# A change to a kernel

A Trainium2 kernel in Tile. Each change is traced through the code before it is run; then its result is given, and at the end why.

## The inputs

From the reference program:

~~~python
D_MODEL = 1024
BATCH = 1
SEQ = 128
DEPTH = 2
DEC_BATCH = 1
DEC_SEQ = 512
PAST_LEN = 256
GRID_W = 64
HEAD_DIM = 64
N_Q_HEADS = 8
N_KV_HEADS = 2
GQA_GROUP = N_Q_HEADS // N_KV_HEADS
ATTN_W = N_Q_HEADS * HEAD_DIM
KV_W = N_KV_HEADS * HEAD_DIM
ROPE_AXIS_PAIRS = HEAD_DIM // 4
ROPE_THETA = 10000.0
Q_BLOCK = 128
SSM_W = D_MODEL // 2
SSM_GROUP = 16
N_SSM_GROUPS = SSM_W // SSM_GROUP
STATE_P = 64
DT_MIN = 1e-3
DT_MAX = 1e-1
FOURIER_W = D_MODEL // 2
FOURIER_GROUPS = 4
FOURIER_GW = FOURIER_W // FOURIER_GROUPS
N_BRANCH = 3
D_IN = ATTN_W + 2 * KV_W + SSM_W + FOURIER_W + N_BRANCH * D_MODEL
SPLITS = [ATTN_W, ATTN_W + KV_W, ATTN_W + 2 * KV_W, ATTN_W + 2 * KV_W + SSM_W,
          ATTN_W + 2 * KV_W + SSM_W + FOURIER_W]
D_FF = ((8 * D_MODEL // 3 + 127) // 128) * 128
CONV_W = 3
EPS = 1e-6
ALPHA = (2 * DEPTH) ** 0.25
BETA = (8 * DEPTH) ** -0.25
kernel_name = "hybrid_diffusion_prefix_trunk_step"
~~~

The reference program's inputs, by name, type and shape:

~~~text
x_prompt: float32 [1, 128, 1024]
x_sample: float32 [1, 512, 1024]
c: float32 [1, 1024]
cache_k: float32 [1, 2, 256, 2, 64]
cache_v: float32 [1, 2, 256, 2, 64]
state_ssm: float32 [1, 2, 2, 32, 64, 2]
c_ctx: float32 [1024]
w_ada: float32 [2, 1024, 6144]
b_ada: float32 [2, 6144]
w_in: float32 [2, 1024, 4864]
q_norm_g: float32 [2, 64]
k_norm_g: float32 [2, 64]
ssm_a_re: float32 [2, 2, 32, 64]
ssm_a_im: float32 [2, 2, 32, 64]
ssm_log_dt: float32 [2, 2, 32]
ssm_b_re: float32 [2, 2, 32, 64, 16]
ssm_b_im: float32 [2, 2, 32, 64, 16]
ssm_c_re: float32 [2, 2, 32, 16, 64]
ssm_c_im: float32 [2, 2, 32, 16, 64]
ssm_d: float32 [2, 512]
w_glu: float32 [2, 512, 512]
b_glu: float32 [2, 512]
w_br_attn: float32 [2, 512, 1024]
w_br_ssm: float32 [2, 512, 1024]
w_br_four: float32 [2, 512, 1024]
w_out: float32 [2, 1024, 1024]
ln1_g: float32 [2, 1024]
ln1_b: float32 [2, 1024]
w_up: float32 [2, 1024, 5632]
conv_w: float32 [2, 3, 5632]
conv_b: float32 [2, 5632]
w_down: float32 [2, 2816, 1024]
ln2_g: float32 [2, 1024]
ln2_b: float32 [2, 1024]
~~~

## The kernel

This version passes the check below. Parts that the changes do not touch are left out, as marked.

~~~python
import math
from contextlib import ExitStack
import numpy as np
import concourse.bass as bass
import concourse.tile as tile
from concourse import mybir
from concourse._compat import with_exitstack
F32 = mybir.dt.float32
F32R = mybir.dt.float32r
I32 = mybir.dt.int32
AF = mybir.ActivationFunctionType
OP = mybir.AluOpType
AX = mybir.AxisListType
PSUM = bass.MemoryType.PSUM
DRAM = bass.MemoryType.DRAM
P = 128
NL = 2
D = 1024
KT = 8
NTOK = 640
HW = (256, 384)
HS = (slice(0, 256), slice(256, 640))
HB = (0, 256, 640)
NPR = 128
NFF = 22
ALPHA = (2 * NL) ** 0.25
EPS = 1e-6
SEG = {0: [(0, 128, 0), (128, 256, 1)], 1: [(0, 384, 1)]}
NCH = 80
VP = 65
class Trunk:
    def __init__(self, ctx, tc, ins, outs):
        self.ctx, self.tc, self.nc = ctx, tc, tc.nc
        self.i, self.o = ins, outs
        tp = tc.tile_pool
        self.const = ctx.enter_context(tp(name="const", bufs=1))
        self.wp = ctx.enter_context(tp(name="wp", bufs=1))
        self.main = ctx.enter_context(tp(name="main", bufs=1))
        self.small = ctx.enter_context(tp(name="small", bufs=1))
# ... lines 40 to 54 stand in the diff
        self.mmx = n
        def off():
            self.mmx = 0
        st.callback(off)
        return st
    def ld(self, dst, src):
        return self.nc.sync.dma_start(dst, src)
    def split(self, h, l, src):
        nc = self.nc
        nc.scalar.copy(h, src)
        nc.vector.tensor_tensor(l, src, h.bitcast(F32), OP.subtract)
    def wunit(self, src, n=1024):
        raw = self.wp.tile([P, 1024], F32, name="wraw", tag="wraw", bufs=3)
        self.ld(raw[:, :n], src)
        h = self.wp.tile([P, 1024], F32R, name="wh", tag="wh", bufs=4)
        l = self.wp.tile([P, 1024], F32R, name="wl", tag="wl", bufs=4)
        self.split(h[:, :n], l[:, :n], raw[:, :n])
        return h, l
    def mm3(self, ps, pairs):
        mm = self.nc.tensor.matmul
        n = len(pairs)
        for j, (wh, wl, xh, xl) in enumerate(pairs):
# ... lines 77 to 79 left out
    def stream(self, tiles, operand, consume, lag):
        loaded = {}
        n = len(tiles)
        def go(j, half):
            key, src, width, offs = tiles[j]
            if src not in loaded:
                loaded[src] = self.wunit(self.usrc(src), width)
            h, l = loaded[src]
            pairs = []
# ... lines 89 to 100 stand in the diff
        name, idx = src
        ap = self.i[name]
# ... lines 103 to 109 stand in the diff
        nc.vector.tensor_scalar(out.bitcast(I32), a.bitcast(I32), -1.0, float(0x5F3759DF), op0=OP.mult, op1=OP.add)
        nc.vector.tensor_scalar(a, v, -0.5, None, op0=OP.mult)
        for _ in range(iters):
            nc.vector.tensor_tensor(b, out, out, OP.mult)
            nc.vector.tensor_tensor(b, b, a, OP.mult)
            nc.vector.scalar_tensor_tensor(out, b, 1.5, out, OP.add, OP.mult)
    def constants(self):
        nc, c = self.nc, self.const
        self.ident = c.tile([P, P], F32, name="ident")
        self.ld(self.ident, self.i["ident"])
        self.ones = c.tile([P, P], F32, name="ones")
        nc.vector.memset(self.ones, 1.0 / D)
        self.x0 = None
    def silu_c(self):
        nc, s = self.nc, self.small
        cv = s.tile([P, KT, 2], F32, name="cv")
        self.ld(cv, self.i["cvec"])
        t = s.tile([P, KT, 2], F32, name="cvt")
        nc.scalar.activation(t, cv, AF.Tanh, scale=0.5)
# ... lines 129 to 133 left out
        for l in range(NL):
            self.mod.append(s.tile([P, 6, KT, 2], F32, name=f"mod{l}"))
            b = s.tile([P, 6, KT], F32, name=f"bada{l}")
            self.ld(b, self.i["b_ada"][l])
            self.bada.append(b)
        self.adar = s.tile([P, 256], F32, name="adar")
# ... lines 140 to 155 stand in the diff
        src = pt[:, :256].rearrange("p (h j q) -> p h j q", h=2, j=4)
# ... lines 157 to 162 stand in the diff
        return t
    def derive_u(self, l):
        nc, s, m = self.nc, self.small, self.mod[l]
        sc = s.tile([P, KT, 2], F32, name=f"su{l}")
# ... lines 167 to 189 left out
    def modsplit(self, src, half, sc, sh, dt, uh, ul):
        nc = self.nc
        t = self.main.tile([P, 384], F32, name="ut", tag="ut", bufs=2)[:, :HW[half]]
        for a, b, v in SEG[half]:
            nc.scalar.activation(uh[:, dt, a:b], src[:, a:b], AF.Identity, bias=sh[:, dt, v:v + 1], scale=sc[:, dt, v:v + 1])
            nc.vector.tensor_scalar(t[:, a:b], src[:, a:b], sc[:, dt, v:v + 1], sh[:, dt, v:v + 1], op0=OP.mult, op1=OP.add)
        nc.vector.tensor_tensor(ul[:, dt], t, uh[:, dt].bitcast(F32), OP.subtract)
    def utiles(self):
        t = {}
        for half in range(2):
# ... lines 200 to 243 stand in the diff
        s = self.small
        p = self.prep
# ... lines 246 to 248 left out
        with tc.tile_pool(name="zoh", bufs=1, side="right") as z:
# ... lines 250 to 351 left out
    def ssm_prep(self, l):
# ... lines 353 to 357 left out
        gl = slice(l * 32, (l + 1) * 32)
        with tc.tile_pool(name=f"prep{l}", bufs=1, side="right") as z, tc.tile_pool(name=f"prps{l}", bufs=1, space=PSUM, side="right") as zp:
            raw = {}
            for n in ("b_re", "b_im", "c_re", "c_im"):
                raw[n] = z.tile([P, 32, 16], F32, name=n)
                self.ld(raw[n], self.i[n][l])
            br, bi, cr, ci = (raw[n] for n in ("b_re", "b_im", "c_re", "c_im"))
# ... lines 365 to 376 left out
            t1 = z.tile([P, 32, 16], F32, name="pt1")
            f = [self.fzero[:, ri, gl].unsqueeze(2).broadcast_to((P, 32, 16)) for ri in range(2)]
            for ri, (x, y, op) in enumerate(((br, bi, OP.subtract), (bi, br, OP.add))):
                V.tensor_tensor(t1, f[0], x, OP.mult)
                V.tensor_tensor(bb[:, ri, :32], f[1], y, OP.mult)
                V.tensor_tensor(bb[:, ri, :32], t1, bb[:, ri, :32], op)
            for d in range(2):
                r = slice(64 * d, 64 * d + 64)
# ... lines 385 to 391 stand in the diff
                def lb(tab):
                    return tab[:, gg].unsqueeze(3).broadcast_to(shp)
                def nb(x):
                    return x[:, gs].unsqueeze(2).broadcast_to(shp)
                def prod(tab, out, ri, a, b, op):
                    ta = z.tile([P, 4, 8, 16], F32, name="pa", tag="pa", bufs=2)
# ... lines 398 to 407 left out
                for hh in range(2):
                    pt = zp.tile([P, 512], F32, name="ptp", tag="ptp", bufs=2)
# ... lines 410 to 438 left out
        for ch in range(8):
# ... lines 440 to 452 left out
        gl = slice(l * 32, (l + 1) * 32)
# ... lines 454 to 466 left out
    def ssm_out(self, l, z, zp, V, U, yd):
        nc = self.nc
        fw, bw = slice(0, 64), slice(64, 128)
        for hf in range(2):
            Y = z.tile([P, 16, NCH], F32, name="Yh", tag="Yh", bufs=1)
            for c4 in range(4):
# ... lines 473 to 485 left out
                for t in range(8):
                    src = pd[g0:g0 + 4, :, (7 - t) * 16:(7 - t) * 16 + P].rearrange("g n q -> n g q")
# ... lines 488 to 504 left out
    def layer(self, l):
        nc, tc = self.nc, self.tc
        st = ExitStack()
        u = self.u
        i = self.i
        sd = self.dram.tile([512, 8, NCH], F32, name=f"sd{l}")
        yd = self.dram.tile([512, 8, NCH], F32, name=f"yd{l}")
        td = self.dram.tile([24, P, NTOK], F32, name=f"td{l}")
        def uop(half, kt, key):
            return u[half, "h"][:, kt], u[half, "l"][:, kt]
# ... lines 515 to 520 stand in the diff
        sre = {}
        def take_s(ct, half, ps):
            if half == 0:
                sre[ct] = z.tile([P, 8, NCH], F32, name="sre", tag="sre", bufs=2)
            nc.scalar.copy(sre[ct][:, :, HB[half] // 8:HB[half + 1] // 8], ps.rearrange("p (c t) -> p t c", t=8))
            if half == 1:
                self.ld(sd[ct * P:(ct + 1) * P], sre[ct])
        self.stream([wz(j) for j in range(4)], uop, take_s, 1)
        U = z.tile([P, 32, NCH], F32, name="U")
        for t in range(8):
            self.ld(U[t * 16:(t + 1) * 16], sd[:, t, :].rearrange("(g n) c -> n g c", n=16))
        X = self.main.tile([P, 5248], F32, name="Vst", tag="X", bufs=1)
        V = X.rearrange("p (s q) -> p s q", q=64)
# ... lines 534 to 566 stand in the diff
            src = yb[:, ct, :, HB[half] // 8:HB[half + 1] // 8].rearrange("p t c -> p c t")
            t3 = t.rearrange("p (c t) -> p c t", t=8)
            nc.vector.scalar_tensor_tensor(t3, t3, 1.0, src, OP.add, OP.mult)
            nc.scalar.activation(sh[half][:, ct], t, AF.Copy, scale=0.25)
            nc.vector.scalar_tensor_tensor(sl[half][:, ct], t, 0.25, sh[half][:, ct].bitcast(F32), OP.mult, OP.subtract)
# ... lines 572 to 583 stand in the diff
                if first:
                    nc.vector.scalar_tensor_tensor(acc, t, 1.0, ps, OP.add, OP.mult)
# ... lines 586 to 588 left out
                if last:
                    self.split(mh[half, "h"][:, dt], mh[half, "l"][:, dt], acc)
            self.stream([(dt, ("w_br", (l, bi, dt // 2)), 1024, [(dt % 2) * 512 + kt * P for kt in range(4)]) for dt in range(8)],
                        operand, take, 1)
# ... lines 593 to 606 stand in the diff
        self.ln[l] = self.lnp(l)
        g1, g2, a2, c2 = self.derive(l)
        r = self.main.tile([P, 5248], F32, name="rt", tag="X", bufs=1)
        rh = [r[:, KT * HB[h]:KT * HB[h + 1]].rearrange("p (k t) -> p k t", k=KT) for h in range(2)]
# ... lines 611 to 617 stand in the diff
                x = rh[half][:, dt, a:b]
                nc.vector.scalar_tensor_tensor(x, ps[:, a:b], g[:, dt, v:v + 1], x, OP.mult, OP.add)
        def take_out(dt, half, ps):
            resid(dt, half, ps, g1)
            self.ln_add(lst, half, rh[half], dt)
            if dt == KT - 1:
                if not u2:
                    u2.update(self.utiles())
                self.ln_finish(lst[half], rh[half], half, a2, c2, self.ln[l][:, 0], self.ln[l][:, 1], u2)
        self.stream([(dt, ("w_out", (l, dt)), 1024, [kt * P for kt in range(8)]) for dt in range(8)],
                    lambda half, kt, key: (mh[half, "h"][:, kt], mh[half, "l"][:, kt]), take_out, 2)
# ... lines 629 to 637 stand in the diff
            nc.gpsimd.tensor_scalar(r[:, dt], r[:, dt], g[:, dt:dt + 1], b[:, dt:dt + 1], op0=OP.mult, op1=OP.add)
        if out is not None:
            self.ld(out[:, :, HS[half]], r)
    def fourier(self, l, uop, wz, fh, fl):
        nc, tc = self.nc, self.tc
        with tc.tile_pool(name=f"fou{l}", bufs=1, side="right") as z, tc.tile_pool(name=f"foup{l}", bufs=1, space=PSUM, side="right") as zp:
            fT = z.tile([P, 4, NTOK], F32, name="fT")
            def take_f(j, half, ps):
                nc.scalar.copy(fT[:, j - 4, HS[half]], ps)
            self.stream([wz(4 + j) for j in range(4)], uop, take_f, 1)
            cd = z.tile([P, 256], F32, name="cd")
            self.ld(cd, self.i["dft_c"])
            lp = z.tile([P, 2, P], F32, name="lp")
            self.ld(lp, self.i["dft_p"])
            ls = z.tile([P, 4, 2, 258], F32, name="ls")
            self.ld(ls, self.i["dft_s"])
            for g in range(4):
                ab = z.tile([P, 5, 256], F32, name="ab", tag="ab", bufs=2)
                for tt in range(5):
                    ps = zp.tile([P, 512], F32, name="psa", tag="psa", bufs=3)
                    nc.tensor.matmul(ps[:, :256], fT[:, g, tt * P:(tt + 1) * P], cd, start=True, stop=True)
                    nc.scalar.copy(ab[:, tt], ps[:, :256])
                f = z.tile([P, NTOK], F32, name="fo", tag="fo", bufs=2)
                ps = zp.tile([P, 512], F32, name="psp", tag="psa", bufs=3)
                for q in range(2):
                    nc.tensor.matmul(ps[:, :P], ab[:, 0, q * P:(q + 1) * P], lp[:, q], start=q == 0, stop=q == 1)
                nc.scalar.copy(f[:, :P], ps[:, :P])
                pq = []
                for q in range(2):
                    ps = zp.tile([P, 512], F32, name="psq", tag="psa", bufs=3)
                    for kt in range(4):
                        nc.tensor.matmul(ps[:, :258], ab[:, 1 + kt, q * P:(q + 1) * P], ls[:, kt, q], start=kt == 0, stop=kt == 3)
                    pq.append(ps)
                qs = z.tile([P, 258], F32, name="qs", tag="qs", bufs=2)
                nc.scalar.copy(qs, pq[1][:, :258])
                nc.vector.tensor_tensor(f[:, P:P + 257], pq[0][:, :257], qs[:, :257], OP.add)
# ... lines 674 to 680 stand in the diff
        def lhs(tt, n, kt):
# ... lines 682 to 804 stand in the diff
        nb = 1 if nk == 1 else 2
        S = zp.tile([P, 2, 512], F32, name="S", tag="S", bufs=2)
        for b in range(nb):
            k0 = 0 if nk == 1 else P + b * 384
            for hl in range(2):
                nc.tensor.matmul(S[:, b, :w], q, kt[:, hl, k0:k0 + w], start=hl == 0, stop=hl == 1)
        sv = S[:, :nb, :w]
        st = z.tile([P, 4], F32, name="st", tag="st", bufs=4)
        nc.vector.tensor_reduce(st[:, 0:1], sv, AX.XY, OP.max)
        nc.vector.tensor_scalar(st[:, 1:2], st[:, 0:1], -0.125, None, op0=OP.mult)
        p = z.tile([P, 768], F32, name="prob", tag="prob", bufs=2)
        pv = p[:, :nb * w].rearrange("p (b w) -> p b w", b=nb)
        nc.scalar.activation(pv, sv, AF.Exp, bias=st[:, 1:2], scale=0.125, accum_out=st[:, 2:3])
        nc.vector.reciprocal(st[:, 3:4], st[:, 2:3])
# ... lines 819 to 825 stand in the diff
    def ffn(self, l, u2, rh, resid, g2):
        nc, tc = self.nc, self.tc
# ... lines 828 to 837 stand in the diff
                pst, act = {}, {}
                def take_up(j, half, ps):
# ... lines 840 to 842 left out
                    A, B = pst.pop((j, 0)), pst.pop((j, 1))
# ... lines 844 to 896 left out
        return ap
    def run(self, layers=NL):
# ... lines 899 to 926 stand in the diff
@with_exitstack
def trunk_kernel(ctx, tc, ins, outs, layers=NL):
    Trunk(ctx, tc, ins, outs).run(layers)
OUTS = {
    "y": (P, KT, NTOK),
    "k": (NL, P, P),
# ... lines 933 to 935 left out
def _layout(a):
    f = np.float32
    A = {k: np.asarray(v) for k, v in a.items()}
# ... lines 939 to 945 left out
    def units(w, n):
# ... lines 947 to 961 left out
    t1 = np.repeat(c, 2, axis=1)
    t2 = np.stack([-s, s], -1).reshape(n, 64)
    r["rope"] = np.stack([t1, t2], 0).reshape(2, 4, P, 64).transpose(2, 0, 1, 3).astype(f)
    for nm, src in (("ck", "cache_k"), ("cv", "cache_v")):
# ... lines 966 to 971 left out
    for nm in ("b_re", "b_im"):
        r[nm] = A["ssm_" + nm].transpose(0, 1, 3, 2, 4).reshape(NL, P, 32, 16)
    for nm in ("c_re", "c_im"):
# ... lines 975 to 991 left out
    cv = np.concatenate([A["conv_w"], A["conv_b"][:, None]], 1).reshape(NL, 4, 2, NFF, P)
# ... lines 993 to 1003 left out
def _collect(res):
    y = res["y"].transpose(1, 0, 2).reshape(D, NTOK).T
    yp = np.ascontiguousarray(y[:NPR])[None]
# ... lines 1007 to 1011 left out
def kernel(**inputs):
    import concourse.bacc as _bacc
    import concourse.tile as _tile
# ... lines 1015 to 1017 left out
    for name, a in _layout(inputs).items():
        arrays[f"in_{name}_dram"] = a
# ... lines 1020 to 1026 stand in the diff
~~~

## The check

Each version is built for the chip and then run in the instruction-level simulator with its race detector on. The run must end, and the outputs must be finite and agree with the reference within bounds. A version can fail by a data race, a semaphore race, a deadlock, NaN or inf, wrong values, a read of memory that it has not written, or a refusal by the build. The simulator fills memory that was never written with NaN and refuses most reads of bytes that still belong to an earlier tile. Tile gives a tile its slot at its first write; tiles of one tag take their slots in the order in which the code first writes them, while other ready work may be reordered; a deadlock over slots is found when the kernel is built.

## Change 1, to the kernel above

~~~diff
--- before.py
+++ after.py
@@ -40,15 +40,12 @@
         self.ps = ctx.enter_context(tp(name="ps", bufs=1, space=PSUM))
         self.dram = ctx.enter_context(tp(name="scr", bufs=1, space=DRAM))
         self.engs = [self.nc.vector, self.nc.gpsimd]
-    def psum(self, tag, shape=(P, 512), pool=None, bufs=None):
-        b = {"sd": 1}.get(tag, bufs)
-        return (pool or self.ps).tile(list(shape), F32, name="ps_" + tag, tag=tag, bufs=b)
-    def mmbank(self):
+    def mmbank(self, nm):
         k = self.mmi % (2 + self.mmx)
         self.mmi += 1
         if k < 2:
-            return self.ps.tile([P, 512], F32, name="ps_mm", tag="mm", bufs=2)
-        return self.mmpool.tile([P, 512], F32, name="ps_mx", tag="mx", bufs=self.mmx)
+            return self.ps.tile([P, 512], F32, name="mm_" + nm, tag="mm", bufs=2)
+        return self.mmpool.tile([P, 512], F32, name="mm_" + nm, tag="mx", bufs=self.mmx)
     def mmextra(self, n):
         st = ExitStack()
         self.mmpool = st.enter_context(self.tc.tile_pool(name=f"mmx{self.mmi}", bufs=1, space=PSUM))
@@ -89,12 +86,13 @@
             for kt, o in enumerate(offs):
                 xh, xl = operand(half, kt, key)
                 pairs.append((h[:, o:o + P], l[:, o:o + P], xh, xl))
-            ps = self.mmbank()
+            ps = self.mmbank(src[0])
             self.mm3(ps[:, :HW[half]], pairs)
             consume(key, half, ps[:, :HW[half]])
         for j in range(n + lag):
             if j < n:
                 go(j, 0)
+            self.fill()
             if j >= lag:
                 go(j - lag, 1)
     def usrc(self, src):
@@ -103,7 +101,7 @@
         for k in idx:
             ap = ap[k]
         return ap
-    def rsqrt(self, out, v, tmp, shape_n, iters=3):
+    def rsqrt(self, out, v, tmp, iters=3):
         nc = self.nc
         a, b = tmp
         nc.vector.tensor_scalar(a.bitcast(I32), v.bitcast(I32), 1, None, op0=OP.logical_shift_right)
@@ -140,16 +138,17 @@
         nc.vector.memset(self.adar, 0.0)
     def ada(self, l, vec):
         nc = self.nc
-        ps = self.psum("sd")
+        ps = self.adp.tile([P, 512], F32, name="adps", tag="ad", bufs=1)
         for kt in range(KT):
             raw = self.wp.tile([P, 1024], F32, name="araw", tag="wraw", bufs=3)
             self.ld(raw, self.i["w_ada"][l][vec][kt])
             for j in range(4):
                 nc.tensor.matmul(ps[32 * j:32 * j + 2, :256], self.cs[:, kt, :], raw[:, 256 * j:256 * (j + 1)],
                                  start=kt == 0, stop=kt == KT - 1, tile_position=(0, 32 * j))
+            yield
         for j in range(4):
             nc.scalar.copy(self.adar[32 * j:32 * j + 2, :], ps[32 * j:32 * j + 2, :256])
-        pt = self.psum("sd")
+        pt = self.adp.tile([P, 512], F32, name="adpt", tag="ad", bufs=1)
         for h in range(2):
             nc.tensor.transpose(pt[:, h * P:(h + 1) * P], self.adar[:, h * P:(h + 1) * P], self.ident)
         m = self.mod[l][:, vec]
@@ -157,6 +156,19 @@
         for v in range(2):
             nc.vector.tensor_tensor(m[:, :, v].rearrange("p (j h) -> p h j", h=2), src[:, :, :, v],
                                     self.bada[l][:, vec].rearrange("p (j h) -> p h j", h=2), OP.add)
+        yield
+    def fill(self, n=1):
+        while n and self.fillers:
+            if next(self.fillers[0], "end") == "end":
+                self.fillers.pop(0)
+            else:
+                n -= 1
+    def adpool(self, names):
+        st = ExitStack()
+        self.adp = st.enter_context(self.tc.tile_pool(name=f"adp{self.mmi}", bufs=1, space=PSUM))
+        self.fillers = [self.ada(l, v) for l, v in names]
+        st.callback(lambda: self.fill(1 << 30))
+        return st
     def lnp(self, l):
         t = self.small.tile([P, 4, KT], F32, name=f"lnp{l}")
         self.ld(t, self.i["lnp"][l])
@@ -200,44 +212,53 @@
             for n in ("h", "l"):
                 t[half, n] = self.main.tile([P, KT, HW[half]], F32R, name=f"u{n}{half}", tag=f"U{half}", bufs=2)
         return t
-    def ln_begin(self):
-        return {}
+    def shift(self, r):
+        nc = self.nc
+        n = r.shape[2]
+        s = self.main.tile([P, 384], F32, name="shs", tag="lns", bufs=3)[:, :n]
+        nc.gpsimd.tensor_tensor(s, r[:, 0], r[:, 1], OP.add)
+        for dt in range(2, KT):
+            nc.gpsimd.tensor_tensor(s, s, r[:, dt], OP.add)
+        ps = self.mmbank("shift")
+        nc.tensor.matmul(ps[:, :n], self.ones, s, start=True, stop=True)
+        for dt in range(KT):
+            nc.vector.tensor_tensor(r[:, dt], r[:, dt], ps[:, :n], OP.subtract)
     def ln_add(self, st, half, r, dt):
         nc = self.nc
-        if dt == 1:
-            s = st[half] = self.main.tile([P, 384], F32, name="lns", tag="lns", bufs=2)[:, :HW[half]]
-            nc.vector.tensor_tensor(s, r[:, 0], r[:, 1], OP.add)
-        elif dt > 1:
-            s = st[half]
-            nc.vector.tensor_tensor(s, s, r[:, dt], OP.add)
-    def ln_half(self, st, r):
+        n = HW[half]
+        sq = self.main.tile([P, 384], F32, name="lnsq", tag="lnsq", bufs=2)[:, :n]
+        eng = nc.gpsimd if dt < 6 else nc.vector
+        if dt == 0:
+            st[half] = [self.main.tile([P, 384], F32, name=f"ln{x}", tag="lns", bufs=3)[:, :n] for x in "sq"]
+            s, q = st[half]
+            nc.scalar.activation(q, r[:, 0], AF.Square)
+            return
+        s, q = st[half]
+        nc.scalar.activation(sq, r[:, dt], AF.Square)
+        eng.tensor_tensor(s, r[:, 0] if dt == 1 else s, r[:, dt], OP.add)
+        eng.tensor_tensor(q, q, sq, OP.add)
+    def ln_half(self, st, n):
         nc, m = self.nc, self.main
-        nt = r.shape[2] // P
-        n = nt * P
-        ps = self.psum("sd")
-        nc.tensor.matmul(ps[:, :n], self.ones, st, start=True, stop=True)
-        q = m.tile([P, 384], F32, name="lnq", tag="lns", bufs=2)[:, :n]
-        for dt in range(KT):
-            nc.vector.tensor_tensor(r[:, dt], r[:, dt], ps[:, :n], OP.subtract)
-            sq = m.tile([P, 384], F32, name="lnsq", tag="lnsq", bufs=2)[:, :n]
-            nc.scalar.activation(sq, r[:, dt], AF.Square)
-            if dt == 0:
-                q0 = sq
-            elif dt == 1:
-                nc.vector.tensor_tensor(q, q0, sq, OP.add)
-            else:
-                nc.vector.tensor_tensor(q, q, sq, OP.add)
-        pv = self.psum("sd")
-        for j in range(nt):
-            nc.tensor.matmul(pv[:, j:j + 1], q[:, j * P:(j + 1) * P], self.ones[:, 0:1], start=True, stop=True)
-        w = m.tile([P, 4, 4], F32, name="lnw", tag="lnw", bufs=2)
-        v, rs, t1, t2 = (w[:, k, :nt] for k in range(4))
-        nc.vector.tensor_scalar(v, pv[:, :nt], EPS / ALPHA ** 2, None, op0=OP.add)
-        self.rsqrt(rs, v, (t1, t2), 3)
-        pr = self.psum("sd")
-        for j in range(nt):
-            nc.tensor.matmul(pr[:, j * P:(j + 1) * P], w[:, 1, j:j + 1].broadcast_to((P, P)), self.ident, start=True, stop=True)
-        return pr
+        s, q = st
+        nt = n // P
+        pv = self.mmbank("lnv")
+        for k, x in enumerate((s, q)):
+            for j in range(nt):
+                nc.tensor.matmul(pv[:, 4 * k + j:4 * k + j + 1], x[:, j * P:(j + 1) * P], self.ones[:, 0:1], start=True, stop=True)
+        w = m.tile([P, 6, 4], F32, name="lnw", tag="lnw", bufs=2)
+        mu, v, rs, t1, t2, nm = (w[:, k, :nt] for k in range(6))
+        nc.vector.tensor_copy(mu, pv[:, :nt])
+        nc.vector.tensor_tensor(t1, mu, mu, OP.mult)
+        nc.vector.scalar_tensor_tensor(v, pv[:, 4:4 + nt], EPS / ALPHA ** 2, t1, OP.add, OP.subtract)
+        self.rsqrt(rs, v, (t1, t2))
+        nc.vector.tensor_tensor(nm, mu, rs, OP.mult)
+        out = []
+        for x in (2, 5):
+            pr = self.mmbank("lnb")
+            for j in range(nt):
+                nc.tensor.matmul(pr[:, j * P:(j + 1) * P], w[:, x, j:j + 1].broadcast_to((P, P)), self.ident, start=True, stop=True)
+            out.append(pr[:, :n])
+        return out
     def ssm_scalars(self):
         nc, tc = self.nc, self.tc
         G = NL * 32
@@ -385,7 +406,7 @@
                 V.tensor_copy(bz[r, d], bb[r])
             for ch in range(8):
                 g0 = ch * 4
-                eng = self.engs[ch % 2]
+                eng = self.engs[int(ch % 4 == 3)]
                 gs = slice(g0, g0 + 4)
                 gg = slice(l * 32 + g0, l * 32 + g0 + 4)
                 shp = (P, 4, 8, 16)
@@ -515,6 +536,7 @@
         def wz(j):
             return (j, ("wz", (l, j)), 1024, [kt * P for kt in range(8)])
         mx = self.mmextra(2)
+        ad = self.adpool([(0, v) for v in (2, 3, 4, 5)] if l == 0 else [])
         s1 = ExitStack()
         z = s1.enter_context(tc.tile_pool(name=f"ssm{l}", bufs=1, side="right"))
         zp = s1.enter_context(tc.tile_pool(name=f"ssmp{l}", bufs=1, space=PSUM, side="right"))
@@ -534,33 +556,33 @@
         self.ssm_scan(l, z, zp, V, U)
         self.ssm_out(l, z, zp, V, U, yd)
         s1.close()
+        gt = {}
+        def take_gate(j, half, ps):
+            if half == 0:
+                gt[j] = self.main.tile([P, NTOK], F32, name="gt", tag="gt", bufs=3)
+            nc.scalar.activation(gt[j][:, HS[half]], ps, AF.Tanh, scale=0.5)
+            if half == 1:
+                self.ld(td[j - 8], gt[j])
+        self.stream([wz(16 + j) for j in range(16)], uop, take_gate, 1)
         br = st.enter_context(tc.tile_pool(name=f"br{l}", bufs=1, side="right"))
+        def brtiles(nm):
+            return [br.tile([P, 4, HW[h]], F32R, name=f"{nm}{h}", tag=f"BR{h}", bufs=3) for h in range(2)]
         s1 = ExitStack()
         z = s1.enter_context(tc.tile_pool(name=f"glu{l}", bufs=1, side="right"))
         yb = z.tile([P, 4, 8, NCH], F32, name="yb")
         for ct in range(4):
             self.ld(yb[:, ct], yd[ct * P:(ct + 1) * P])
-        gh = [br.tile([P, 4, HW[h]], F32R, name=f"gh{h}", tag=f"BR{h}", bufs=3) for h in range(2)]
-        glo = [br.tile([P, 4, HW[h]], F32R, name=f"gl{h}", tag=f"BR{h}", bufs=3) for h in range(2)]
+        gh, glo = ([z.tile([P, 4, HW[h]], F32R, name=f"{n}{h}") for h in range(2)] for n in ("gh", "gl"))
         for half in range(2):
             for ct in range(4):
                 src = yb[:, ct, :, HB[half] // 8:HB[half + 1] // 8].rearrange("p t c -> p c t")
                 h = gh[half][:, ct].rearrange("p (c t) -> p c t", t=8)
                 nc.scalar.copy(h, src)
                 nc.vector.tensor_tensor(glo[half][:, ct].rearrange("p (c t) -> p c t", t=8), src, h.bitcast(F32), OP.subtract)
-        gt = {}
-        def take_gate(j, half, ps):
-            if half == 0:
-                gt[j] = self.main.tile([P, NTOK], F32, name="gt", tag="gt", bufs=2)
-            nc.scalar.activation(gt[j][:, HS[half]], ps, AF.Tanh, scale=0.5)
-            if half == 1:
-                self.ld(td[j - 8], gt[j])
-        self.stream([wz(8 + j) for j in range(24)], uop, take_gate, 1)
         bg = self.small.tile([P, 4], F32, name=f"bg{l}")
         self.ld(bg, i["b_glu"][l])
         nc.vector.tensor_scalar(bg, bg, 0.5, None, op0=OP.mult)
-        sh = [br.tile([P, 4, HW[h]], F32R, name=f"sh{h}", tag=f"BR{h}", bufs=3) for h in range(2)]
-        sl = [br.tile([P, 4, HW[h]], F32R, name=f"sl{h}", tag=f"BR{h}", bufs=3) for h in range(2)]
+        sh, sl = brtiles("sh"), brtiles("sl")
         def take_glu(ct, half, ps):
             t = z.tile([P, 384], F32, name="glut", tag="glut", bufs=2)[:, :HW[half]]
             nc.scalar.activation(t, ps, AF.Tanh, scale=0.25, bias=bg[:, ct:ct + 1])
@@ -572,12 +594,19 @@
         self.stream([(ct, ("w_glu", (l, ct // 2)), 1024, [(ct % 2) * 512 + kt * P for kt in range(4)]) for ct in range(4)],
                     lambda half, kt, key: (gh[half][:, kt], glo[half][:, kt]), take_glu, 1)
         s1.close()
+        fh, fl = brtiles("fh"), brtiles("fl")
+        self.fourier(l, uop, wz, fh, fl)
+        z = st.enter_context(tc.tile_pool(name=f"att{l}", bufs=1, side="right"))
+        QT, KTt, vt = self.qkv(l, z)
+        self.stream([wz(8 + j) for j in range(8)], uop, take_gate, 1)
+        ad.close()
+        mx.close()
         m = {}
         def branch(bi, first, last, operand, mh=None):
             tl = {}
             def take(dt, half, ps):
                 if half == 0:
-                    tl[dt] = self.main.tile([P, NTOK], F32, name="tl", tag="tl", bufs=2)
+                    tl[dt] = self.main.tile([P, NTOK], F32, name="tl", tag="gt", bufs=3)
                     self.ld(tl[dt], td[bi * 8 + dt])
                 t = tl[dt][:, HS[half]]
                 acc = m["t"][:, dt, HS[half]]
@@ -593,14 +622,9 @@
         xm = self.main.tile([P, 5248], F32, name="mt", tag="X", bufs=1)
         m["t"] = xm[:, :5120].rearrange("p (k t) -> p k t", t=NTOK)
         branch(1, True, False, lambda half, kt, key: (sh[half][:, kt], sl[half][:, kt]))
-        fh = [br.tile([P, 4, HW[h]], F32R, name=f"fh{h}", tag=f"BR{h}", bufs=3) for h in range(2)]
-        fl = [br.tile([P, 4, HW[h]], F32R, name=f"fl{h}", tag=f"BR{h}", bufs=3) for h in range(2)]
-        self.fourier(l, uop, wz, fh, fl)
-        mx.close()
         branch(2, False, False, lambda half, kt, key: (fh[half][:, kt], fl[half][:, kt]))
-        ah = [br.tile([P, 4, HW[h]], F32R, name=f"ah{h}", tag=f"BR{h}", bufs=3) for h in range(2)]
-        al = [br.tile([P, 4, HW[h]], F32R, name=f"al{h}", tag=f"BR{h}", bufs=3) for h in range(2)]
-        self.attention(l, ah, al)
+        ah, al = brtiles("ah"), brtiles("al")
+        self.attention(l, QT, KTt, vt, ah, al)
         mh = self.utiles()
         branch(0, False, True, lambda half, kt, key: (ah[half][:, kt], al[half][:, kt]), mh)
         st.close()
@@ -611,7 +635,9 @@
         xsrc = self.i["xt"] if l == 0 else self.xd
         for half in range(2):
             self.ld(rh[half], xsrc[:, :, HS[half]])
-        lst = self.ln_begin()
+        for half in range(2):
+            self.shift(rh[half])
+        lst = {}
         u2 = {}
         def resid(dt, half, ps, g):
             for a, b, v in SEG[half]:
@@ -629,9 +655,10 @@
         self.ffn(l, u2, rh, resid, g2)
     def ln_finish(self, s, r, half, a, c, g, b, u, out=None):
         nc = self.nc
-        pr = self.ln_half(s, r)
+        pr, pn = self.ln_half(s, HW[half])
         for dt in range(KT):
-            nc.vector.tensor_tensor(r[:, dt], r[:, dt], pr[:, :HW[half]], OP.mult)
+            nc.vector.tensor_tensor(r[:, dt], r[:, dt], pr, OP.mult)
+            nc.vector.tensor_tensor(r[:, dt], r[:, dt], pn, OP.subtract)
             if u is not None:
                 self.modsplit(r[:, dt], half, a, c, dt, u[half, "h"], u[half, "l"])
         for dt in range(KT):
@@ -674,7 +701,7 @@
                 nc.vector.tensor_tensor(f[:, P + 257:][:, ::-1], pq[0][:, 1:256], qs[:, 1:256], OP.subtract)
                 for half in range(2):
                     self.split(fh[half][:, g], fl[half][:, g], f[:, HS[half]])
-    def attention(self, l, ah, al):
+    def qkv(self, l, z):
         nc, tc, i = self.nc, self.tc, self.i
         V = nc.vector
         u = self.u
@@ -682,123 +709,124 @@
             half = int(tt >= 2)
             a = tt * P - HB[half]
             return u[half, n][:, kt, a:a + P]
-        with tc.tile_pool(name=f"att{l}", bufs=1, side="right") as z:
-            KTt = z.tile([P, 2, 2, 896], F32R, name="KTt")
-            vt = z.tile([P, 7, P], F32, name="vt")
-            QT = []
-            with tc.tile_pool(name=f"qkv{l}", bufs=1, side="right") as y, \
-                    tc.tile_pool(name=f"qkvp{l}", bufs=1, space=PSUM, side="right") as yp:
-                rt = y.tile([P, 2, 4, 64], F32, name="rope")
-                self.ld(rt, i["rope"])
-                gq = y.tile([P, 2, 2, 64], F32, name="gq")
-                self.ld(gq, i["qkg"][l].partition_broadcast(P))
-                tab = {}
-                for w in range(2):
-                    for q in range(2):
-                        tab[w, q] = y.tile([P, 4, 64], F32, name=f"rt{w}{q}")
-                        V.tensor_tensor(tab[w, q], rt[:, q], gq[:, w, q].unsqueeze(1).broadcast_to((P, 4, 64)), OP.mult)
-                self.ld(vt[:, 5:7], i["cv"][l])
-                ck = y.tile([P, 2, P], F32, name="ck")
-                self.ld(ck, i["ck"][l])
-                def ksplit(src, kt0):
-                    ks = y.tile([P, 2, 2, 2, 64], F32R, name="ks", tag="ks", bufs=2)
-                    s = src.rearrange("p (k d) -> p k d", k=2).unsqueeze(2).broadcast_to((P, 2, 2, 64))
-                    nc.scalar.copy(ks[:, 0], s)
-                    V.tensor_tensor(ks[:, 1], s, ks[:, 0].bitcast(F32), OP.subtract)
-                    pt = yp.tile([P, 512], F32, name="ptk", tag="ptk", bufs=2)
-                    for hl in range(2):
-                        for kv in range(2):
-                            nc.tensor.transpose(pt[:, (kv * 2 + hl) * P:(kv * 2 + hl + 1) * P],
-                                                ks[:, hl, kv].rearrange("p a d -> p (a d)").bitcast(F32), self.ident)
-                    nc.scalar.copy(KTt[:, :, :, kt0 * P:(kt0 + 1) * P], pt.rearrange("p (k h t) -> p k h t", k=2, h=2))
-                for c in range(2):
-                    ksplit(ck[:, c], 5 + c)
-                def project(chunk):
-                    units = [self.wunit(i["wqkv"][l][chunk][h]) for h in range(2)]
-                    nh = 2 if chunk == 2 else 4
-                    raw = y.tile([P, 5, 256], F32, name="qraw", tag="qraw", bufs=2)
-                    ms = y.tile([P, 5, 4], F32, name="ms", tag="ms", bufs=2)
+        KTt = z.tile([P, 2, 2, 896], F32R, name="KTt")
+        vt = z.tile([P, 7, P], F32, name="vt")
+        QT = [self.main.tile([P, 8, HW[h]], F32R, name=f"qt{h}", tag=f"U{h}", bufs=2) for h in range(2)]
+        with tc.tile_pool(name=f"qkv{l}", bufs=1, side="right") as y, \
+                tc.tile_pool(name=f"qkvp{l}", bufs=1, space=PSUM, side="right") as yp:
+            rt = y.tile([P, 2, 4, 64], F32, name="rope")
+            self.ld(rt, i["rope"])
+            gq = y.tile([P, 2, 2, 64], F32, name="gq")
+            self.ld(gq, i["qkg"][l].partition_broadcast(P))
+            tab = {}
+            for w in range(2):
+                for q in range(2):
+                    tab[w, q] = y.tile([P, 4, 64], F32, name=f"rt{w}{q}")
+                    V.tensor_tensor(tab[w, q], rt[:, q], gq[:, w, q].unsqueeze(1).broadcast_to((P, 4, 64)), OP.mult)
+            self.ld(vt[:, 5:7], i["cv"][l])
+            ck = y.tile([P, 2, P], F32, name="ck")
+            self.ld(ck, i["ck"][l])
+            def ksplit(src, kt0):
+                ks = y.tile([P, 2, 2, 2, 64], F32R, name="ks", tag="ks", bufs=2)
+                s = src.rearrange("p (k d) -> p k d", k=2).unsqueeze(2).broadcast_to((P, 2, 2, 64))
+                nc.scalar.copy(ks[:, 0], s)
+                V.tensor_tensor(ks[:, 1], s, ks[:, 0].bitcast(F32), OP.subtract)
+                pt = yp.tile([P, 512], F32, name="ptk", tag="ptk", bufs=2)
+                for hl in range(2):
+                    for kv in range(2):
+                        nc.tensor.transpose(pt[:, (kv * 2 + hl) * P:(kv * 2 + hl + 1) * P],
+                                            ks[:, hl, kv].rearrange("p a d -> p (a d)").bitcast(F32), self.ident)
+                nc.scalar.copy(KTt[:, :, :, kt0 * P:(kt0 + 1) * P], pt.rearrange("p (k h t) -> p k h t", k=2, h=2))
+            for c in range(2):
+                ksplit(ck[:, c], 5 + c)
+            def project(chunk):
+                units = [self.wunit(i["wqkv"][l][chunk][h]) for h in range(2)]
+                nh = 2 if chunk == 2 else 4
+                raw = y.tile([P, 5, 256], F32, name="qraw", tag="qraw", bufs=2)
+                ms = y.tile([P, 5, 4], F32, name="ms", tag="ms", bufs=2)
+                for tt in range(5):
+                    ps = self.mmbank("qkv")
+                    k = 0
+                    for kt in range(8):
+                        h, lo = units[kt // 4]
+                        c0 = (kt % 4) * 256
+                        for lt, w in ((lhs(tt, "h", kt), h), (lhs(tt, "h", kt), lo), (lhs(tt, "l", kt), h)):
+                            nc.tensor.matmul(ps[:, :256], lt, w[:, c0:c0 + 256], start=k == 0, stop=k == 23)
+                            k += 1
+                    nc.scalar.copy(raw[:, tt], ps[:, :256])
+                    sq = y.tile([P, 256], F32, name="sq", tag="t2", bufs=2)
+                    nc.scalar.activation(sq[:, :nh * 64], ps[:, :nh * 64], AF.Square, scale=0.125)
+                    V.tensor_reduce(ms[:, tt, :nh], sq[:, :nh * 64].rearrange("p (h d) -> p h d", d=64), AX.X, OP.add)
+                return raw, ms
+            def finish(chunk, raw, ms):
+                nh = 2 if chunk == 2 else 4
+                rs = y.tile([P, 5, 4], F32, name="rs", tag="rs", bufs=2)
+                ta = y.tile([P, 2, 5, 4], F32, name="rta", tag="rta", bufs=2)
+                V.tensor_scalar(ms[:, :, :nh], ms[:, :, :nh], EPS, None, op0=OP.add)
+                self.rsqrt(rs[:, :, :nh], ms[:, :, :nh], (ta[:, 0, :, :nh], ta[:, 1, :, :nh]))
+                x = raw[:, :, :nh * 64].rearrange("p t (h d) -> p t h d", d=64)
+                V.tensor_tensor(x, x, rs[:, :, :nh].unsqueeze(3).broadcast_to((P, 5, nh, 64)), OP.mult)
+                w = 1 if chunk == 2 else 0
+                V.tensor_tensor(x[:, 0], x[:, 0], gq[:, w, 0].unsqueeze(1).broadcast_to((P, nh, 64)), OP.mult)
+                for tt in range(1, 5):
+                    t2 = y.tile([P, 4, 64], F32, name="t2", tag="t2", bufs=2)
+                    xs = x[:, tt].rearrange("p h (i j) -> p h i j", j=2)[:, :, :, ::-1]
+                    s2 = tab[w, 1][:, tt - 1].rearrange("p (i j) -> p i j", j=2).unsqueeze(1).broadcast_to((P, nh, 32, 2))
+                    V.tensor_tensor(t2[:, :nh].rearrange("p h (i j) -> p h i j", j=2), xs, s2, OP.mult)
+                    V.tensor_tensor(x[:, tt], x[:, tt], tab[w, 0][:, tt - 1].unsqueeze(1).broadcast_to((P, nh, 64)), OP.mult)
+                    V.tensor_tensor(x[:, tt], x[:, tt], t2[:, :nh], OP.add)
+                if chunk == 2:
+                    self.ld(self.o["k"][l], raw[:, 0, :P])
+                    self.ld(self.o["v"][l], raw[:, 0, P:])
+                    nc.scalar.copy(vt[:, 0:5], raw[:, :, P:])
                     for tt in range(5):
-                        ps = yp.tile([P, 512], F32, name="psq", tag="psq", bufs=1)
-                        k = 0
-                        for kt in range(8):
-                            h, lo = units[kt // 4]
-                            c0 = (kt % 4) * 256
-                            for lt, w in ((lhs(tt, "h", kt), h), (lhs(tt, "h", kt), lo), (lhs(tt, "l", kt), h)):
-                                nc.tensor.matmul(ps[:, :256], lt, w[:, c0:c0 + 256], start=k == 0, stop=k == 23)
-                                k += 1
-                        nc.scalar.copy(raw[:, tt], ps[:, :256])
-                        sq = y.tile([P, 256], F32, name="sq", tag="t2", bufs=2)
-                        nc.scalar.activation(sq[:, :nh * 64], ps[:, :nh * 64], AF.Square, scale=0.125)
-                        V.tensor_reduce(ms[:, tt, :nh], sq[:, :nh * 64].rearrange("p (h d) -> p h d", d=64), AX.X, OP.add)
-                    return raw, ms
-                def finish(chunk, raw, ms):
-                    nh = 2 if chunk == 2 else 4
-                    rs = y.tile([P, 5, 4], F32, name="rs", tag="rs", bufs=2)
-                    ta = y.tile([P, 2, 5, 4], F32, name="rta", tag="rta", bufs=2)
-                    V.tensor_scalar(ms[:, :, :nh], ms[:, :, :nh], EPS, None, op0=OP.add)
-                    self.rsqrt(rs[:, :, :nh], ms[:, :, :nh], (ta[:, 0, :, :nh], ta[:, 1, :, :nh]), 20)
-                    x = raw[:, :, :nh * 64].rearrange("p t (h d) -> p t h d", d=64)
-                    V.tensor_tensor(x, x, rs[:, :, :nh].unsqueeze(3).broadcast_to((P, 5, nh, 64)), OP.mult)
-                    w = 1 if chunk == 2 else 0
-                    V.tensor_tensor(x[:, 0], x[:, 0], gq[:, w, 0].unsqueeze(1).broadcast_to((P, nh, 64)), OP.mult)
-                    for tt in range(1, 5):
-                        t2 = y.tile([P, 4, 64], F32, name="t2", tag="t2", bufs=2)
-                        xs = x[:, tt].rearrange("p h (i j) -> p h i j", j=2)[:, :, :, ::-1]
-                        s2 = tab[w, 1][:, tt - 1].rearrange("p (i j) -> p i j", j=2).unsqueeze(1).broadcast_to((P, nh, 32, 2))
-                        V.tensor_tensor(t2[:, :nh].rearrange("p h (i j) -> p h i j", j=2), xs, s2, OP.mult)
-                        V.tensor_tensor(x[:, tt], x[:, tt], tab[w, 0][:, tt - 1].unsqueeze(1).broadcast_to((P, nh, 64)), OP.mult)
-                        V.tensor_tensor(x[:, tt], x[:, tt], t2[:, :nh], OP.add)
-                    if chunk == 2:
-                        self.ld(self.o["k"][l], raw[:, 0, :P])
-                        self.ld(self.o["v"][l], raw[:, 0, P:])
-                        nc.scalar.copy(vt[:, 0:5], raw[:, :, P:])
-                        for tt in range(5):
-                            ksplit(raw[:, tt, :P], tt)
-                        return
-                    qt = self.main.tile([P, 4, NTOK], F32R, name="qt", tag="U1", bufs=2)
-                    QT.append(qt)
-                    for tt in range(5):
-                        qs = y.tile([P, 4, 2, 64], F32R, name="qs", tag="qs", bufs=2)
-                        nc.scalar.copy(qs[:, :, 0], x[:, tt])
-                        V.tensor_tensor(qs[:, :, 1], x[:, tt], qs[:, :, 0].bitcast(F32), OP.subtract)
-                        pt = yp.tile([P, 512], F32, name="ptq", tag="ptk", bufs=2)
-                        for h in range(4):
-                            nc.tensor.transpose(pt[:, h * P:(h + 1) * P], qs[:, h].rearrange("p a d -> p (a d)").bitcast(F32), self.ident)
-                        nc.scalar.copy(qt[:, :, tt * P:(tt + 1) * P], pt.rearrange("p (h t) -> p h t", h=4))
-                p2, p0 = project(2), project(0)
-                finish(2, *p2)
-                p1 = project(1)
-                finish(0, *p0)
-                finish(1, *p1)
-            with tc.tile_pool(name=f"attp{l}", bufs=1, space=PSUM, side="right") as zp, tc.tile_pool(name=f"atts{l}", bufs=1, side="right") as z:
-                groups = [("p", [0]), ("s", [0, 1]), ("s", [2, 3])]
-                for kind, qbs in groups:
-                    for pair in range(4):
-                        nk = 1 if kind == "p" else 6
-                        nq = len(qbs) * P
-                        PT = [z.tile([P, 6, 256], F32, name="PT", tag="PT", bufs=3) for _ in range(2)]
+                        ksplit(raw[:, tt, :P], tt)
+                    return
+                for tt in range(5):
+                    qs = y.tile([P, 4, 2, 64], F32R, name="qs", tag="qs", bufs=2)
+                    nc.scalar.copy(qs[:, :, 0], x[:, tt])
+                    V.tensor_tensor(qs[:, :, 1], x[:, tt], qs[:, :, 0].bitcast(F32), OP.subtract)
+                    pt = yp.tile([P, 512], F32, name="ptq", tag="ptk", bufs=2)
+                    for h in range(4):
+                        nc.tensor.transpose(pt[:, h * P:(h + 1) * P], qs[:, h].rearrange("p a d -> p (a d)").bitcast(F32), self.ident)
+                    o = tt * P - HB[tt >= 2]
+                    nc.scalar.copy(QT[tt >= 2][:, chunk * 4:chunk * 4 + 4, o:o + P], pt.rearrange("p (h t) -> p h t", h=4))
+            p2, p0 = project(2), project(0)
+            finish(2, *p2)
+            p1 = project(1)
+            finish(0, *p0)
+            finish(1, *p1)
+        return QT, KTt, vt
+    def attention(self, l, QT, KTt, vt, ah, al):
+        nc, tc = self.nc, self.tc
+        with tc.tile_pool(name=f"attp{l}", bufs=1, space=PSUM, side="right") as zp, tc.tile_pool(name=f"atts{l}", bufs=1, side="right") as z:
+            groups = [("p", [0]), ("s", [0, 1]), ("s", [2, 3])]
+            for kind, qbs in groups:
+                for pair in range(4):
+                    nk = 1 if kind == "p" else 6
+                    nq = len(qbs) * P
+                    PT = [z.tile([P, 6, 256], F32, name="PT", tag="PT", bufs=3) for _ in range(2)]
+                    for hh in range(2):
+                        hd = pair * 2 + hh
+                        kv = hd // 4
+                        for qi, qb in enumerate(qbs):
+                            tt = 0 if kind == "p" else 1 + qb
+                            q0 = tt * P - HB[tt >= 2]
+                            self.softmax(z, zp, QT[tt >= 2][:, hd, q0:q0 + P], KTt[:, kv], nk, PT[hh][:, :, qi * P:(qi + 1) * P])
+                    po = self.mmbank("pv")
+                    kv = pair // 2
+                    for kt in range(nk):
+                        vk = kt if kind == "p" else kt + 1
                         for hh in range(2):
-                            hd = pair * 2 + hh
-                            kv = hd // 4
-                            qt = QT[hd // 4]
-                            for qi, qb in enumerate(qbs):
-                                q0 = 0 if kind == "p" else P + qb * P
-                                self.softmax(z, zp, qt[:, hd % 4, q0:q0 + P], KTt[:, kv], nk, PT[hh][:, :, qi * P:(qi + 1) * P])
-                        po = zp.tile([P, 512], F32, name="po", tag="pt", bufs=1)
-                        kv = pair // 2
-                        for kt in range(nk):
-                            vk = kt if kind == "p" else kt + 1
-                            for hh in range(2):
-                                nc.tensor.matmul(po[64 * hh:64 * hh + 64, :nq], vt[:, vk, kv * 64:kv * 64 + 64], PT[hh][:, kt, :nq],
-                                                 start=kt == 0, stop=kt == nk - 1, tile_position=(0, 64 * hh), skip_group_check=True)
-                        t0 = 0 if kind == "p" else P + qbs[0] * P
-                        for half in range(2):
-                            o = HB[half]
-                            a, b = max(t0, o), min(t0 + nq, HB[half + 1])
-                            if a < b:
-                                self.split(ah[half][:, pair, a - o:b - o], al[half][:, pair, a - o:b - o],
-                                           po[:, a - t0:b - t0])
+                            nc.tensor.matmul(po[64 * hh:64 * hh + 64, :nq], vt[:, vk, kv * 64:kv * 64 + 64], PT[hh][:, kt, :nq],
+                                             start=kt == 0, stop=kt == nk - 1, tile_position=(0, 64 * hh), skip_group_check=True)
+                    t0 = 0 if kind == "p" else P + qbs[0] * P
+                    for half in range(2):
+                        o = HB[half]
+                        a, b = max(t0, o), min(t0 + nq, HB[half + 1])
+                        if a < b:
+                            self.split(ah[half][:, pair, a - o:b - o], al[half][:, pair, a - o:b - o],
+                                       po[:, a - t0:b - t0])
     def softmax(self, z, zp, q, kt, nk, dst):
         nc = self.nc
         w = P if nk == 1 else 384
@@ -819,7 +847,7 @@
         nc.vector.tensor_scalar(p[:, :nb * w], p[:, :nb * w], st[:, 3:4], None, op0=OP.mult)
         for b in range(0, nk, 3):
             n = min(3, nk - b)
-            pt = zp.tile([P, 512], F32, name="pt", tag="pt", bufs=1)
+            pt = zp.tile([P, 512], F32, name="pt", tag="pt", bufs=2)
             for j in range(n):
                 nc.tensor.transpose(pt[:, j * P:(j + 1) * P], p[:, (b + j) * P:(b + j + 1) * P], self.ident)
             nc.scalar.copy(dst[:, b:b + n], pt[:, :n * P].rearrange("p (j t) -> p j t", j=n))
@@ -828,10 +856,10 @@
         cw = self.small.tile([P, 2 * NFF, 4], F32, name=f"cw{l}")
         self.ld(cw, self.i["conv"][l])
         chunks = [(0, 8), (8, 16), (16, 22)]
-        lst = self.ln_begin()
+        lst = {}
         last = l == NL - 1
         nu = {}
-        with tc.tile_pool(name=f"ffn{l}", bufs=1, side="right") as z, self.mmextra(5):
+        with tc.tile_pool(name=f"ffn{l}", bufs=1, side="right") as z, self.mmextra(5), self.adpool([(l + 1, v) for v in range(6)] if l + 1 < NL else []):
             for ci, (c0, c1) in enumerate(chunks):
                 n = c1 - c0
                 hh = {(half, x): z.tile([P, 8, HW[half]], F32R, name="hh", tag=f"hh{half}", bufs=3) for half in range(2) for x in "hl"}
@@ -899,28 +927,28 @@
         nc, tc = self.nc, self.tc
         self.wbd, self.wcd, self.pd = {}, {}, {}
         self.mmi = self.mmx = 0
+        self.fillers = []
         self.ln = {}
         self.constants()
         self.silu_c()
-        self.ada(0, 1)
-        self.ada(0, 0)
+        with self.adpool([(0, 1), (0, 0)]):
+            pass
         xs = self.main.tile([P, 5248], F32, name="xs", tag="X", bufs=1)
         xs = [xs[:, KT * HB[h]:KT * HB[h + 1]].rearrange("p (k t) -> p k t", k=KT) for h in range(2)]
         for half in range(2):
             self.ld(xs[half], self.i["xt"][:, :, HS[half]])
         with tc.tile_pool(name="prept", bufs=1, side="right") as self.prep:
             self.ssm_scalars()
-            for l in range(NL):
-                self.ssm_prep(l)
+            self.ssm_prep(0)
+            late = tc.cur_priority
+            tc.cur_priority += 4000
+            self.ssm_prep(1)
+            tc.cur_priority = late
         sc, sh = self.derive_u(0)
         self.u = self.utiles()
         for half in range(2):
             for dt in range(KT):
                 self.modsplit(xs[half][:, dt], half, sc, sh, dt, self.u[half, "h"], self.u[half, "l"])
-        for vec in (2, 3, 4, 5):
-            self.ada(0, vec)
-        for vec in range(6):
-            self.ada(1, vec)
         self.xd = self.dram.tile([P, KT, NTOK], F32, name="xd")
         for l in range(layers):
             self.layer(l)
@@ -1020,7 +1048,7 @@
         ins[name] = nc.dram_tensor(f"in_{name}_dram", a.shape, mybir.dt.from_np(a.dtype), kind="ExternalInput").ap()
     for name, shape in OUTS.items():
         outs[name] = nc.dram_tensor(f"out_{name}_dram", shape, F32, kind="ExternalOutput").ap()
-    with _tile.TileContext(nc) as tc:
+    with _tile.TileContext(nc, schedule_with_timeline_sim=True) as tc:
         trunk_kernel(tc, ins, outs)
     r = _run(nc, [arrays], core_ids=[0])
     return _collect({n: r.results[0][f"out_{n}_dram"] for n in OUTS})
~~~

### Trace

1. Hunks in order.
 - `psum` goes; `mmbank(nm)` only gains names.
 - `stream` calls `self.fill()`. `rsqrt` loses an argument; q/k norms drop from 20 to 3 iterations.
 - `ada` becomes a generator on pool `adp`, tag `ad`, 1 bank.
 - New `shift`, `ln_add`, `ln_half`: tag `lns` bufs 3, four `mmbank` uses.
 - `ssm_prep` engine choice changes.
 - `layer`: the gates are split in two; gh/gl move to the glu pool. `brtiles` (tags BR0/BR1, bufs 3) serves sh, sl, fh, fl, ah, al. Fourier, qkv and eight gates now come before branch 1.
 - `ln_finish` subtracts a second row tile. `qkv` is split from `attention`; QT takes tags U0/U1; `pt` gets bufs 2.
 - `ffn` opens an adpool; `run` raises the priority number around `ssm_prep(1)`; the simulator schedule flag is set.

2. PSUM banks. In fourier: mm 2, mx 2, ad 1, psa 3 = 8. In qkv: 5 + ptk 2 = 7. In attention: mm 2, S 2 tiles of 2 banks = 4, pt 2 = 8. In ffn: mm 2, mx 5, ad 1 = 8. The Trainium skill's PSUM page gives 8 banks per partition, so all fit. Fourier fills the memory: the right side has just 3 banks.

3. Ada generators. Are mod values written before their reads? `st.callback(lambda: self.fill(1 << 30))` is registered after the pool, so it runs first at close and drains everything. `ad.close()` precedes `self.derive(l)`. In ffn, 6 vectors need 6 × 9 = 54 steps; the caller of `derive_u(l+1)` is among the left-out lines, so that order cannot be closed here. Bank `ad`: the four copies read `adps` before `adpt` is first written. The four column tiles use quadrants 0, 32, 64 and 96, so their start flags clear separate zero regions.

4. LN maths. After `shift` the rows are centred; the later residual moves the mean. `ln_half` forms mu, E[x²] + eps − mu², rs and nm = mu·rs, then x·rs − nm. The columns of `self.ones` hold 1/D, so the sums over partitions are means. In `shift` and `ln_add` GpSimd gets only `r`, `s`, `q`, `sq`, all SBUF. The vector op reading `pv[:, 4:4 + nt]` takes one PSUM tensor, t1 being SBUF.

5. Tag `lns`, bufs 3. Live tiles: q0, s0, q1, s1, four in all; s1 is first written at half 1, dt 1 (j = 3), before half 0 ends at j = 7. Does s1 stop half 0? Half 1's bank is read by `resid`, which needs no s1; `q` and `sq` additions need no s1 either. Half 0 reaches dt 7, the `lnv` matmuls read s0 and q0, and a slot opens. No cycle closes.

6. QT on U0/U1. Both slots of each tag hold u's h and l, and u is last read by `self.stream([wz(8 + j) for j in range(8)], ...)`, after qkv in code. Blocked QT copies hold `ptk` and `qs`, not mm banks or wp tiles. Taken alone, the gate matmuls can go ahead and free u. This works only if qkv's own banks drain.

7. BR tags, first writes by half: sh and sl in `take_glu`, then fh and fl in `self.split(fh[half][:, g], fl[half][:, g], ...)`, inside fourier. Slots: sh = 1, sl = 2, fh = 3, fl = a fourth. With bufs 3, fl needs sh or sl released. Their last reader is `branch(1, True, False, lambda ... sh ... sl)`, now after fourier, qkv and the gates. Before the change branch 1 stood ahead of fourier. Can branch 1 overtake the blocked fl write?

8. State of fourier with fl blocked. g = 0: f tile 0 is full, held by the unfinished subtraction into fl. g = 1: f tile 1 is held too; `fo` has 2 bufs. g = 2: `nc.scalar.copy(f[:, :P], ps[:, :P])` has no f slot, so psp keeps a bank; pq[0] keeps a second, since its reader also writes f. pq[1] drains into qs (the two earlier qs tiles are finished). g = 3: five psa tiles pass through the third bank into ab, then its psp takes that bank and cannot drain. All three psa banks are held, and the last g's psq matmuls, which read `ls` and `ab`, are unissued.

9. What does qkv need? `qkvp` opens on the right after `foup` closes. By step 2 just 3 banks exist there, so the 2 `ptk` banks must overlap psa banks that step 8 leaves held. `ksplit` writes `pt` there, so it waits. KTt (2·2·896·4 = 14336 bytes) also opens on the right where fou stood.

10. Could project still drain the shared mm/mx banks? In the most favourable layout, raw for chunk 2 and chunk 0 get their two `qraw` slots. `finish(2)` must run ksplit on chunk 2's raw through ptk, so it never ends and its slot stays. `project(1)` then writes five `mmbank("qkv")` tiles, each drained by `nc.scalar.copy(raw[:, tt], ...)` into a third `qraw` tile with no slot. The mm/mx ring has 2 + 2 = 4 banks, and five tiles fill it. If raw overlaps fourier's bytes, the ring fills already at `project(2)`.

11. The gate stream takes its banks from the same tags, and branch 1 from `mm`, later in first-write order. They cannot pass project's tiles. Cycle: fl slot ← branch 1 reads of sh/sl ← mm bank ← project's raw slot ← ksplit's ptk bank ← fourier's psa bank ← f slot ← fl write. Reordering of ready work does not help, since each member waits for a slot.

12. Tag `gt`: td[8..23] come from keys 16 to 31 and td[0..7] from keys 8 to 15, both through `td[j - 8]`; branches 1, 2 and 0 read 8, 16 and 0 onward. Pool closing is last-in-first-out on each side: ad then mx on the left, att then br on the right. The changed QT column index `tt * P - HB[tt >= 2]` gives 0, 128, then 0, 128, 256, inside 256 and 384.

13. Weighing: the unseen `derive_u` position and the accuracy of three rsqrt iterations are only possible concerns and would show at run time. The slot cycle of steps 7 to 11 is in layer 0, needs no unlucky timing, and would be met while the kernel is being scheduled. The forecast is a deadlock over slots found at build.

Verdict before the run: it deadlocks (chance of passing: 10 in 100).

### Result

The version deadlocked.

~~~text
DeadlockException: Deadlock detected!
Tile wh_4989 (needed by I-4991, InstTensorCopy from kernel.py::61) is waiting for a slot of tag 'wh' (without tag= or offset=, a tile's tag is its name) of pool 'wp' (bufs=4); all of that tag's slots are held by wh_4590, wh_4596, wh_4749, wh_4755.
Tile araw_5337 (needed by I-5338, InstDMACopy from kernel.py::58) is waiting for a slot of tag 'wraw' of pool 'wp' (bufs=3); all of that tag's slots are held by wraw_4987, wraw_4993, wraw_5304.
Tile fl0_4106 (needed by I-4420, InstTensorTensor from kernel.py::62) is waiting for a slot of tag 'BR0' of pool 'br0' (bufs=3); all of that tag's slots are held by fh0_4104, sh0_3910, sl0_3912.
Tile fl1_4107 (needed by I-4422, InstTensorTensor from kernel.py::62) is waiting for a slot of tag 'BR1' of pool 'br0' (bufs=3); all of that tag's slots are held by fh1_4105, sh1_3911, sl1_3913.
Tile fo_4478 (needed by I-4482, InstTensorCopy from kernel.py::691) is waiting for a slot of tag 'fo' (without tag= or offset=, a tile's tag is its name) of pool 'fou0' (bufs=2); all of that tag's slots are held by fo_4400, fo_4439.
Tile psq_4522 (needed by I-4523, InstMatmult from kernel.py::696) is waiting for a slot of tag 'psa' of pool 'foup0' (bufs=3); all of that tag's slots are held by psp_4479, psp_4518, psq_4483.
Tile mm_qkv_4718 (needed by I-4719, InstMatmult from kernel.py::754) is waiting for a slot of tag 'mm' of pool 'ps' (bufs=2); all of that tag's slots are held by mm_qkv_4602, mm_qkv_4631.
Tile mm_qkv_4790 (needed by I-4791, InstMatmult from kernel.py::754) is waiting for a slot of tag 'mx' of pool 'mmx0' (bufs=2); all of that tag's slots are held by mm_qkv_4660, mm_qkv_4689.
If the tiles on a line above must be live at the same time, raise bufs= for their tag or give some of them another tag.
  line 1051, in kernel: with _tile.TileContext(nc, schedule_with_timeline_sim=True) as tc:
~~~

## Trying a fix

Step 7 found it: fl0_4106 and fl1_4107 wait in BR0 and BR1, all three slots held by sh, sl and fh. The fo, psa, mm and mx lines are steps 8 and 10. Running branch 1 before fourier frees sh and sl without the 10240 bytes of a fourth buffer.

~~~diff
--- before.py
+++ after.py
@@ -595,11 +595,4 @@
                     lambda half, kt, key: (gh[half][:, kt], glo[half][:, kt]), take_glu, 1)
         s1.close()
-        fh, fl = brtiles("fh"), brtiles("fl")
-        self.fourier(l, uop, wz, fh, fl)
-        z = st.enter_context(tc.tile_pool(name=f"att{l}", bufs=1, side="right"))
-        QT, KTt, vt = self.qkv(l, z)
-        self.stream([wz(8 + j) for j in range(8)], uop, take_gate, 1)
-        ad.close()
-        mx.close()
         m = {}
         def branch(bi, first, last, operand, mh=None):
@@ -623,4 +616,11 @@
         m["t"] = xm[:, :5120].rearrange("p (k t) -> p k t", t=NTOK)
         branch(1, True, False, lambda half, kt, key: (sh[half][:, kt], sl[half][:, kt]))
+        fh, fl = brtiles("fh"), brtiles("fl")
+        self.fourier(l, uop, wz, fh, fl)
+        z = st.enter_context(tc.tile_pool(name=f"att{l}", bufs=1, side="right"))
+        QT, KTt, vt = self.qkv(l, z)
+        self.stream([wz(8 + j) for j in range(8)], uop, take_gate, 1)
+        ad.close()
+        mx.close()
         branch(2, False, False, lambda half, kt, key: (fh[half][:, kt], fl[half][:, kt]))
         ah, al = brtiles("ah"), brtiles("al")
~~~

Branch 1 now takes its mm and mx banks before fourier and reads td[8..15], already stored by the first gate stream. Its end frees two slots per BR tag, so fl fits in three, then ah and, once branch 2 has read fh and fl, al. No space is added. QT still waits for the later gate stream, whose banks stay free. The hidden place of derive_u and the lns ring are the remaining risks. Chance of passing: 77 in 100.

The patched version passed the check.

The patched version passed the check and was not run on a chip. The run confirms that three slots per BR tag and three for `lns` are enough, and that `derive_u` stands late enough. The patch cures the fault by restoring branch 1's place ahead of fourier. It gives up only that part of the reordering: fourier, qkv and the eight gates still precede branch 2.

## Why change 1 failed

A tag's slots go in first-write order, and a release must not depend on a later tile of a ring that is already stuck. The rule comes from the way Tile gives out slots, and the message bears it out. Before the change, `branch(1, ...)` stood ahead of fourier, so the last reader of `sh` and `sl` took its PSUM banks and weight tiles before anything could wait on `fl`.

On a chip. The build stops while the instructions are being ordered, so no program exists and nothing reaches a chip.

The trace in hindsight. Step 7 decided it: a fourth BR tile against three slots, with the releasing reader moved behind fourier. Step 8's holders match the message exactly.

Step 11 is false in one link: "project's raw slot ← ksplit's ptk bank". The message shows the ring already full at the fifth tile of `project(2)`, before any `qraw` slot could run out. Step 10 had offered that case conditionally. The trace also left out the full `wh` and `wraw` rings.

Step 1 is false where it says that the q/k norms drop from 20 to 3 iterations. In the old call `self.rsqrt(..., 20)` the 20 went to the unused `shape_n`, and `iters` kept its default of 3, so the change leaves the iteration count as it was.

Step 3 rested on left-out lines for `derive_u`. The patched version keeps that placement and passed, so that doubt of step 13 closes for this check. Its doubt about three rsqrt iterations had no ground in the change. It also keeps `lns` at three slots, which agrees with step 5 that no cycle closes there.

To carry over. When a phase is moved ahead of the last reader of tiles that share its output tag, count that tag's live tiles at the phase's last first write. Then check whether the moved-back reader needs any PSUM or weight ring that the blocked phases fill first.
